# A change to a kernel

A Trainium2 kernel in raw Bass for eight cores. Each change is traced through the code before it is run; then its result is given, and at the end why.

## The inputs

From the reference program:

~~~python
D_MODEL = 1024
BATCH = 8
SEQ = 2048
DEPTH = 1
DEC_BATCH = 128
DEC_SEQ = 8
PAST_LEN = 16384
PAGE_SIZE = 128
MIX_WIDTH = D_MODEL
CONV_DIM = MIX_WIDTH // 2
CONV_GROUPS = 8
CONV_K = 3
HEADS_B = 8
HEAD_DIM_B = (MIX_WIDTH - CONV_DIM) // HEADS_B
CHUNK_DIM = HEADS_B * HEAD_DIM_B
CHUNK = 128
D_FF = ((8 * D_MODEL // 3 + 127) // 128) * 128
PLE_DIM = 256
IN_COLS = 3 * CONV_DIM + 2 * CHUNK_DIM
EPS = 1e-6
kernel_name = "hymba_conv_gmlp_macaron_step"
def setup_inputs(seed: int = 0) -> dict:
    key = jax.random.key(seed)
    ks = iter(jax.random.split(key, 40))
    f32 = jnp.float32
    def nrm(shape, scale):
        return jax.random.normal(next(ks), shape, f32) * scale
    def gain(shape):
        return 1.0 + 0.05 * jax.random.normal(next(ks), shape, f32)
    d = {}
    d["x_prompt"] = nrm((BATCH, SEQ, D_MODEL), 1.0)
    d["x_sample"] = nrm((DEC_BATCH, DEC_SEQ, D_MODEL), 1.0)
    d["p_prompt"] = nrm((DEPTH, BATCH, SEQ, PLE_DIM), 1.0)
    d["p_sample"] = nrm((DEPTH, DEC_BATCH, DEC_SEQ, PLE_DIM), 1.0)
    d["state_conv"] = nrm((DEPTH, DEC_BATCH, CONV_K - 1, CONV_DIM), 1.0)
    d["ffn1_pre_g"] = gain((DEPTH, D_MODEL))
    d["ffn1_post_g"] = gain((DEPTH, D_MODEL))
    d["ffn1_w_gate"] = nrm((DEPTH, D_MODEL, D_FF), D_MODEL ** -0.5)
    d["ffn1_w_up"] = nrm((DEPTH, D_MODEL, D_FF), D_MODEL ** -0.5)
    d["ffn1_w_down"] = nrm((DEPTH, D_FF, D_MODEL), D_FF ** -0.5)
    d["mix_pre_g"] = gain((DEPTH, D_MODEL))
    d["mix_post_g"] = gain((DEPTH, D_MODEL))
    d["w_in"] = nrm((DEPTH, D_MODEL, IN_COLS), D_MODEL ** -0.5)
    d["conv_w"] = nrm((DEPTH, CONV_K, CONV_DIM), CONV_K ** -0.5)
    d["v_norm_g"] = gain((DEPTH, HEADS_B, HEAD_DIM_B))
    d["w_s"] = nrm((DEPTH, HEADS_B, CHUNK, CHUNK), CHUNK ** -0.5)
    d["b_s"] = 1.0 + nrm((DEPTH, HEADS_B, CHUNK), 0.1)
    d["out_g_a"] = gain((DEPTH, CONV_DIM))
    d["out_g_b"] = gain((DEPTH, CHUNK_DIM))
    d["w_out"] = nrm((DEPTH, MIX_WIDTH, D_MODEL), MIX_WIDTH ** -0.5)
    d["ffn2_pre_g"] = gain((DEPTH, D_MODEL))
    d["ffn2_post_g"] = gain((DEPTH, D_MODEL))
    d["ffn2_w_gate"] = nrm((DEPTH, D_MODEL, D_FF), D_MODEL ** -0.5)
    d["ffn2_w_up"] = nrm((DEPTH, D_MODEL, D_FF), D_MODEL ** -0.5)
    d["ffn2_w_down"] = nrm((DEPTH, D_FF, D_MODEL), D_FF ** -0.5)
    d["ple_w_gate"] = nrm((DEPTH, D_MODEL, D_MODEL), D_MODEL ** -0.5)
    d["ple_w_proj"] = nrm((DEPTH, PLE_DIM, D_MODEL), PLE_DIM ** -0.5)
    d["ple_post_g"] = gain((DEPTH, D_MODEL))
    return d
~~~

## The kernel

This version passes the check below. Parts that the changes do not touch are left out, as marked.

~~~python
import numpy as np
import concourse.bass as bass
import concourse.mybir as mybir
from concourse.bass_utils import run_bass_kernel_spmd
F32 = mybir.dt.float32
BF16 = mybir.dt.bfloat16
AF = mybir.ActivationFunctionType
ALU = mybir.AluOpType
AX = mybir.AxisListType
NCORES = 8
D = 1024
FF = 2816
NFF = 22
SEQ = 2048
NSAMP = 128
NTOK = SEQ + NSAMP
WMAX = 1152
PLE = 256
EPS = 1e-6
NSLOT = 8
SLOT_EL = 4096
HALF = SLOT_EL // 2
NFILL = 44
# ... lines 24 to 27 left out
NGC = 32
F_GU = (0, 24)
F_DOWN = (11, 35)
# ... lines 31 to 36 stand in the diff
        self.known, self.at, self.n, self.step = known, {}, 0, step
    def up(self, *key):
        self.n += self.step
        self.at[key] = self.n
        return self.sem, self.step
    def done(self, *key):
        return self.sem, self.known[key] if self.known is not None else 1
    def all(self):
        return self.sem, self.known["all"] if self.known is not None else 1
class Pass:
    def __init__(self, idx, rows, tiles, sample):
# ... lines 48 to 53 stand in the diff
    def tile_of(self, b):
        return [ti for ti in range(self.nt) if b in self.blocks(ti)][0]
    def split(self, ti):
# ... lines 57 to 69 stand in the diff
]
D1, WO, D2 = range(3)
def turn_no(p, st, b):
    return (0, 27)[p] + st * PASSES[p].nb + b
def build_program(known):
    nc = bass.Bass("TRN2", target_bir_lowering=False)
    def din(name, shape):
        return nc.dram_tensor(name, list(shape), F32, kind="ExternalInput").ap()
    def dout(name, shape):
        return nc.dram_tensor(name, list(shape), F32, kind="ExternalOutput").ap()
    x_d = din("x", [NTOK, D])
    xT_d = din("xT", [128, 8 * NTOK])
    pT_d = din("pT", [128, 2, NTOK])
# ... lines 83 to 86 left out
    w_d = din("w", [NFILL, 128, SLOT_EL])
# ... lines 88 to 96 left out
    nT_t = nc.alloc_sbuf_tensor("nT", [128, 8, WMAX], BF16)
    big_t = nc.alloc_sbuf_tensor("big", [128, 2 * BIGF], BF16)
    ring_t = nc.alloc_sbuf_tensor("ring", [128, NSLOT, SLOT_EL], BF16)
    gain_t = nc.alloc_sbuf_tensor("gains", [128, 3, D], F32)
    zsc_t = nc.alloc_sbuf_tensor("zsc", [128, 2, D], F32)
    sg_t = nc.alloc_sbuf_tensor("sg", [128, 2, 512], F32)
    nbr_t = nc.alloc_sbuf_tensor("nbr", [128, 2, 8, 128], BF16)
# ... lines 104 to 108 left out
    st_t = nc.alloc_sbuf_tensor("st", [128, 16, 4], F32)
# ... lines 110 to 115 left out
    def tally(name, step=1):
        tallies[name] = t = Tally(nc, name, None if known is None else known[name], step)
        return t
    slot_in = [[tally("slot%d_%d" % (i, hf), 16) for hf in range(2)] for i in range(NSLOT)]
    gain_in = [tally("gain%d" % i, 16) for i in range(3)]
    turn_in = [tally("turn%d" % i, 16) for i in range(2)]
    h_in = [tally("h%d" % b, 16) for b in range(9)]
    xt_in = [[tally("xt%d_%d" % (i, c), 16) for c in range(2)] for i in range(3)]
# ... lines 124 to 126 left out
    pt_in = tally("pT", 16)
    small_out = tally("small", 16)
    vo_out = tally("vo", 16)
    y_out = [tally("y%d" % b, 16) for b in range(9)]
    pool_set = tally("pool_set")
    pe_xstat = tally("pe_xstat")
    pe_gu = tally("pe_gu")
    pe_tok = tally("pe_tok")
    pe_mix = tally("pe_mix")
    pe_stat = tally("pe_stat")
    pe_emb = tally("pe_emb")
# ... lines 138 to 144 left out
    dve_x = tally("dve_x")
    dve_gu = tally("dve_gu")
    dve_post = tally("dve_post")
    dve_pre = tally("dve_pre")
    dve_conv = tally("dve_conv")
    dve_mix = tally("dve_mix")
    dve_v = tally("dve_v")
# ... lines 152 to 157 stand in the diff
    def bank_ap(i):
        return ps[i // 2][:, 512 * (i % 2):512 * (i % 2) + 512]
    def bank_of(*key):
        return bank_ap(where(*key))
    def pair_of(*key):
        return ps[where(*key) // 2]
    bigf = big_t[:].bitcast(F32)
    hmid = big_t[:, 0:NFF * WMAX].rearrange("p (j s) -> p j s", j=NFF)
    ZR, YAB, MIXO = 0, 4608, 9216
    pT_v = bigf[:, 12672:12672 + 1152].bitcast(BF16).rearrange("p (k s) -> p k s", k=2)
# ... lines 168 to 189 left out
        return gain_t[:, i % 3, :]
    def gcol(i):
        return gc_t[:, i:i + 1]
# ... lines 193 to 199 stand in the diff
            return k8(bigf[:, 4096:6144].bitcast(BF16))
        return nT_t[:, :, c0:c0 + w]
    sg_flat = sg_t[:].rearrange("p a s -> p (a s)")
# ... lines 203 to 216 left out
    def h8(ap):
        return ap.rearrange("p (h d) -> p h d", h=8)
    def v_no(P, b):
# ... lines 220 to 232 stand in the diff
        free = [None] * 8
        def bank(key, freed):
            i = ring["n"] % 8
            ring["n"] += 1
            if free[i] is not None:
                pe.wait_ge(*free[i])
# ... lines 239 to 241 left out
        def pair(key, freed):
            i = (ring["n"] + 1) // 2 % 4
            ring["n"] = 2 * i + 2
            for j in (2 * i, 2 * i + 1):
                if free[j] is not None and (j % 2 == 0 or free[j] != free[j - 1]):
                    pe.wait_ge(*free[j])
            free[2 * i] = free[2 * i + 1] = freed
            place[key] = 2 * i
            return bank_ap(2 * i), bank_ap(2 * i + 1)
# ... lines 251 to 253 left out
        def x_stat(p, ti):
            c0, w = PASSES[p].tiles[ti]
            freed = act_x.done("ln", p, ti) if p == 1 and ti == 0 else dve_x.done("apply", p, ti, 7)
# ... lines 257 to 266 left out
        def gate_up(P, ffn):
            p = P.idx
            seen = set()
            for s, ti in P.gu_units(ffn):
                c0, w = P.tiles[ti]
                f = 44 * p + F_GU[ffn] + s
                for jj in range(2):
                    j = 2 * s + jj
                    wg = k8(slot(f)[:, 2048 * jj:2048 * jj + 1024])
# ... lines 276 to 282 stand in the diff
                    for k in range(8):
                        if ffn == 0 and ti not in seen:
                            pe.wait_ge(*dve_x.done("apply", p, ti, k))
                        ins = pe.matmul(out[:, 0:w], wg[:, k, :], nT_t[:, k, c0:c0 + w], start=(k == 0), stop=(k == 7))
                    seen.add(ti)
                    ins.then_inc(*pe_gu.up("g", p, ffn, j, ti))
                    out = bank(("u", p, ffn, j, ti), dve_gu.done(p, ffn, j, ti))
                    for k in range(8):
                        ins = pe.matmul(out[:, 0:w], wu[:, k, :], nT_t[:, k, c0:c0 + w], start=(k == 0), stop=(k == 7))
                    ins.then_inc(*pe_gu.up("u", p, ffn, j, ti))
                if p == 0 and ffn == 0 and (s, ti) == (2, 0):
                    x_stat(0, 2)
# ... lines 295 to 303 stand in the diff
                    for hf, out in enumerate(outs):
                        o = (k % 4) * 1024 + 512 * hf
                        ins = pe.matmul(out, lhs(k), slot(f0 + k // 4)[:, o:o + 512], start=(k == 0), stop=(k == nk - 1))
                    if k == nk - 1:
                        ins.then_inc(*pe_tok.up(*key))
                    elif k % 4 == 3:
                        ins.then_inc(*pe_tok.up("slot", f0 + k // 4))
                return
            for hf, out in enumerate(outs):
                for k in range(nk):
                    if first and hf == 0 and k % 4 == 0:
                        landed(f0 + k // 4)
                    o = (k % 4) * 1024 + 512 * hf
                    ins = pe.matmul(out, lhs(k), slot(f0 + k // 4)[:, o:o + 512], start=(k == 0), stop=(k == nk - 1))
# ... lines 318 to 329 stand in the diff
            out = bank((kind, p, ti, c), freed)
            if ti == 0 and c == 0:
                landed(44 * p + f)
# ... lines 333 to 336 left out
            ins.then_inc(*pe_mix.up(kind, p, ti, c))
# ... lines 338 to 388 left out
        def out_projection(P):
            p = P.idx
            for b in range(P.nb):
                outs = pair(("tok", p, WO, b), dve_post.done("scale", p, WO, b))
# ... lines 393 to 398 left out
        def gate(P, b, final):
            p = P.idx
            outs = pair(("gate", p, b), act_ple.done("sig", p, b))
# ... lines 402 to 404 left out
        def embed(P, b):
            p = P.idx
            outs = pair(("emb", p, b), dve_ple.done("prod half", 1, 7, 1) if (p, b) == (1, 7) else dve_ple.done("prod", p, b))
# ... lines 408 to 416 left out
        def gate_by_halves(P, b):
            p = P.idx
            outs = pair(("gate", p, b), act_ple.done("sig half", p, b, 1))
            pe.wait_ge(*turn_in[turn_no(p, D2, b) % 2].done(turn_no(p, D2, b)))
            for hf, out in enumerate(outs):
# ... lines 422 to 425 left out
                ins.then_inc(*pe_tok.up("gate half", p, b, hf))
        pe.wait_ge(*pool_set.done("ones"))
        warm_up(110)
        x_stat(0, 0)
        warm_up(70)
        x_stat(0, 1)
# ... lines 432 to 441 stand in the diff
                    for b in grp:
                        gate(P, b, b == 8)
                        if b == 3:
# ... lines 445 to 457 left out
    def act_program():
        act = nc.scalar
        def ladder(t, key, s, c, n):
            act.wait_ge(*t.done("sum", *key))
            act.activation(out=s[:, 1:2], in_=s[:, 0:1], func=AF.Ln, bias=c * EPS,
                           scale=c / n).then_inc(*t.up("ln", *key))
            act.wait_ge(*t.done("ln", *key))
            act.activation(out=s[:, 2:3], in_=s[:, 1:2], func=AF.Exp, scale=-0.5).then_inc(*t.up("rstd", *key))
        def x_square(p, ti):
            X = k8(XT[p, ti])
            sqt = x_sq_at(p, ti)
            for i in range(4):
# ... lines 470 to 473 left out
                elif i == 0:
                    act.wait_ge(*xt_in[ti][0].done(p))
                act.activation(out=sqt[:, 2 * i:2 * i + 2, :], in_=X[:, 2 * i:2 * i + 2, :],
                               func=AF.Square).then_inc(*act_x.up("sq", p, ti, i))
        def x_rstd(p, ti):
            w = PASSES[p].tiles[ti][1]
            src = bank_of("x", p, ti)[:, 0:w]
            dst = gain(NGAIN + GMPRE)[:, 0:512] if (p, ti) == (1, 0) else src
            act.wait_ge(*pe_xstat.done(p, ti))
            act.activation(out=dst, in_=src, func=AF.Ln, bias=EPS, scale=0.5).then_inc(*act_x.up("ln", p, ti))
            act.wait_ge(*act_x.done("ln", p, ti))
# ... lines 485 to 491 stand in the diff
                for jj in range(2):
                    j = 2 * s + jj
                    act.wait_ge(*pe_gu.done("g", p, ffn, j, ti))
                    if n % 2 in prior:
                        act.wait_ge(*dve_gu.done(*prior[n % 2]))
                    act.activation(out=sg_t[:, n % 2, 0:w], in_=bank_of("g", p, ffn, j, ti)[:, 0:w],
                                   func=AF.Silu).then_inc(*act_silu.up(p, ffn, j, ti))
# ... lines 499 to 505 left out
                    x_square(1, 1)
                if p == 1 and ffn == 0 and (s, ti) == (1, 0):
# ... lines 508 to 518 stand in the diff
            act.wait_ge(*pe_tok.done(p, st, b))
            act.activation(out=junk_of(b, j0), in_=k8(pair_of("tok", p, st, b)[:]), func=AF.Square,
                           accum_out=s[:, 0:1]).then_inc(*act_post.up("sum", p, st, b))
            ladder(act_post, (p, st, b), s, c, D)
        def pre(P, st, b):
            p = P.idx
            s = stat_pre[p, st, b]
            t = turn_no(p, st, b)
            act.wait_ge(*dve_post.done("h", p, st, b))
            if t >= 2:
                act.wait_ge(*turn_in[t % 2].done(t - 2))
            act.activation(out=nbr_t[:, t % 2, :, :], in_=h_t[:, b, :], func=AF.Square,
                           accum_out=s[:, 0:1]).then_inc(*act_pre.up("sum", p, st, b))
            ladder(act_pre, (p, st, b), s, 1.0, D)
        def stat_rstd(P, ti, half):
# ... lines 534 to 541 left out
            act.activation(out=dst, in_=bank_of("stat", p, ti, half)[:, 0:w], func=AF.Ln, bias=EPS,
                           scale=1.0).then_inc(*act_mix.up("ln", p, ti, half))
# ... lines 544 to 554 left out
        def mixer(P):
            p = P.idx
            for ti in range(P.nt):
# ... lines 558 to 568 left out
                for c in range(4):
                    act.wait_ge(*dve_conv.done("z", p, ti, c))
                    ins = act.activation(out=yab[:, c, c0:c0 + wp], in_=z[:, c, 2:2 + wp], func=AF.Copy,
                                         scale=gcol(CW + 8 + c))
# ... lines 573 to 640 left out
        def embedding_final(P):
# ... lines 642 to 654 left out
            for hf in range(2):
                cols = slice(512 * hf, 512 * hf + 512)
# ... lines 657 to 661 left out
            for hf in range(2):
                cols = slice(512 * hf, 512 * hf + 512)
# ... lines 664 to 666 left out
                if hf == 0:
                    act.wait_ge(*act_ple.done("sum half", p, 7, 0))
                    act.activation(out=q[:, 0:1], in_=q[:, 0:1], func=AF.Copy, bias=EPS,
                                   scale=1.0 / D).then_inc(*act_ple.up("mean half", p, 7))
            act.wait_ge(*act_ple.done("sum half", p, 7, 1))
            act.activation(out=q[:, 2:3], in_=q[:, 1:2], func=AF.Ln, bias=q[:, 0:1],
                           scale=1.0 / D).then_inc(*act_ple.up("ln", p, 7))
            act.wait_ge(*act_ple.done("ln", p, 7))
            act.activation(out=q[:, 3:4], in_=q[:, 2:3], func=AF.Exp, scale=-0.5).then_inc(*act_ple.up("rstd", p, 7))
        act.wait_ge(*pool_set.done("ones"))
        act.activation(out=st_t[:, 0, 0:1], in_=ones_t[:, 0:1], func=AF.Ln)
        for ti in range(2):
            x_square(0, ti)
            x_rstd(0, ti)
# ... lines 681 to 686 stand in the diff
            mixer(P)
            act.wait_ge(*vo_out.done(p))
            stat_rstd(P, P.nt - 1, 1)
            for b in range(P.nb):
                post(P, WO, b, 1.0, 0)
# ... lines 692 to 697 stand in the diff
                embedding_first(P)
            else:
                embedding_final(P)
# ... lines 701 to 703 left out
        for P in PASSES:
# ... lines 705 to 724 left out
    def zsc_owner(P, ti):
        b = P.nb - 1
        return b if b % 2 == ti % 2 else b - 1
    def dve_program():
# ... lines 729 to 731 left out
        def tt(out, in0, in1, op=ALU.mult):
            return dve.tensor_tensor(out=out, in0=in0, in1=in1, op=op)
        def x_apply(p, ti):
            c0, w = PASSES[p].tiles[ti]
            X = k8(XT[p, ti])
            r = gain(NGAIN + GMPRE)[:, 0:512] if (p, ti) == (1, 0) else bank_of("x", p, ti)
            dve.wait_ge(*act_x.done("rstd", p, ti))
            for k in range(8):
                stt(nT_t[:, k, c0:c0 + w], X[:, k, :], gcol(CG1 + k), r[:, 0:w]).then_inc(*dve_x.up("apply", p, ti, k))
        def rooms_free(j):
            for x in range(j * 576 // 1024, (j * 576 + 575) // 1024 + 1):
                if x < 4:
                    dve.wait_ge(*y_out[x].done(0, x))
                elif 8 <= x < 11:
# ... lines 746 to 756 stand in the diff
                        rooms_free(j)
# ... lines 758 to 776 stand in the diff
            s = stat_post[p, st, b]
            room = zsc_t[:, b % 2, :]
# ... lines 779 to 790 stand in the diff
            dve.wait_ge(*dve_post.done("scale", p, st, b))
            dve.wait_ge(*act_post.done("rstd", p, st, b))
            if st == D1:
                dve.wait_ge(*h_in[b].done(p, b))
            stt(h_t[:, b, :], room, s[:, 2:3], h_t[:, b, :], ALU.mult, ALU.add).then_inc(*dve_post.up("h", p, st, b))
        def pre(P, st, b):
            p = P.idx
            g = NGAIN * p + (GMPRE if st == D1 else G2PRE)
            t = turn_no(p, st, b)
            dve.wait_ge(*act_pre.done("rstd", p, st, b))
            if b == 0:
                dve.wait_ge(*gain_in[g % 3].done(g))
            stt(nbr_t[:, t % 2, :, :], k8(h_t[:, b, :]), stat_pre[p, st, b][:, 2:3],
                k8(gain(g))).then_inc(*dve_pre.up(p, st, b))
# ... lines 805 to 955 left out
        def embedding_final(P):
# ... lines 957 to 977 left out
            for hf, cols in enumerate(halves):
                dve.wait_ge(*dve_ple.done("zg half", p, 7, hf))
                ins = stt(gb_cols(7, cols), zg_of(7)[:, cols], stat_ple[p, 7][:, 3:4], h_t[:, 7, cols], ALU.mult, ALU.add)
                ins.then_inc(*dve_ple.up("y half", p, 7, hf))
        X = k8(XT[0, 0])
        for i in (1, 3):
            dve.wait_ge(*xt_in[0][i // 2].done(0))
            x2 = X[:, 2 * i:2 * i + 2, :]
            tt(x_sq_at(0, 0)[:, 2 * i:2 * i + 2, :], x2, x2).then_inc(*dve_x.up("sq", 0, 0, i))
        dve.wait_ge(*gcol_in.all())
        x_apply(0, 0)
# ... lines 989 to 994 stand in the diff
            mixer(P)
            norm_apply(P, P.nt - 1)
            for b in range(P.nb):
                post(P, WO, b, GMPOST)
# ... lines 999 to 1004 stand in the diff
            if P.idx == 0:
                embedding_first(P)
            else:
                embedding_final(P)
    def pool_program():
        pool = nc.gpsimd
        def freed(f):
            p, i = divmod(f, NFILL)
# ... lines 1013 to 1020 stand in the diff
                    pool.wait_ge(*pe_tok.done(p, (D1, D2)[ffn], nb - 1))
            if F_C <= i <= F_U and i != F_V:
# ... lines 1023 to 1049 stand in the diff
        set_up(pool.memset(ones_t[:], 1.0 / 512.0), "ones")
        set_up(pool.memset(mask_v, 1.0), "mask")
        set_up(pool.affine_select(out=mask_v, in_=mask_v, compare_op=ALU.is_ge, fill=0.0, base=0,
# ... lines 1053 to 1056 left out
        set_up(pool.affine_select(out=mbd3, in_=mbd3, compare_op=ALU.is_ge, fill=0.0, base=7,
                                  pattern=[[8, 16], [0, 8]], channel_multiplier=-1), "block high")
        set_up(pool.affine_select(out=mbd_v, in_=mbd_v, compare_op=ALU.is_ge, fill=0.0, base=0,
# ... lines 1060 to 1095 stand in the diff
            c0, w = PASSES[p].tiles[ti]
            o = 8 * (c0 if p == 0 else WMAX + c0)
            n = 8 * w // parts
            for i in range(parts):
                sp.dma_start(out=XT[p, ti][:, i * n:(i + 1) * n],
                             in_=xT_d[:, o + i * n:o + (i + 1) * n]).then_inc(*xt_in[ti][i].up(p))
        def x_load(p, b):
            r = PASSES[p].rows[b]
            sp.dma_start(out=h_t[:, b, :], in_=x_d[r:r + 128, :]).then_inc(*h_in[b].up(p, b))
# ... lines 1105 to 1107 left out
        def turn(p, st, b):
            t = turn_no(p, st, b)
            sp.wait_ge(*dve_pre.done(p, st, b))
            if t >= 1:
                sp.wait_ge(*turn_in[(t - 1) % 2].done(t - 1))
            sp.dma_start(out=nT_t[:, :, b * 128:(b + 1) * 128], in_=nbr_t[:, t % 2, :, :],
                         transpose=True).then_inc(*turn_in[t % 2].up(t))
        def store(P, b):
            r = P.rows[b]
            sp.wait_ge(*dve_ple.done("y", P.idx, b))
            sp.dma_start(out=y_d[r:r + 128, :], in_=gb(b)).then_inc(*y_out[b].up(P.idx, b))
# ... lines 1119 to 1128 stand in the diff
        for b in range(3):
            x_load(0, b)
        sp.dma_start(out=wst_v, in_=wsT_d).then_inc(*const_in.up("ws"))
        sp.dma_start(out=wss_v, in_=wsS_d).then_inc(*const_in.up("wss"))
        sp.dma_start(out=sct_t[:], in_=sc_d).then_inc(*const_in.up("sc"))
        for hf in range(2):
# ... lines 1135 to 1139 left out
        for P in PASSES:
# ... lines 1141 to 1209 left out
    def cols(v, n):
        return v.reshape(n, 128).T
# ... lines 1212 to 1274 left out
~~~

## The check

Each version is built for the chip and then run in the instruction-level simulator with its race detector on. The run must end, and the outputs must be finite and agree with the reference within bounds. A version can fail by a data race, a semaphore race, a deadlock, NaN or inf, wrong values, a read of memory that it has not written, or a refusal by the build. The simulator fills memory that was never written with NaN and refuses most reads of bytes that still belong to an earlier tile.

## Change 1, to the kernel above

~~~diff
--- before.py
+++ after.py
@@ -31,6 +31,13 @@
 F_C, F_H, F_V, F_B, F_U = 17, 18, 19, 20, 21
 F_OUT, F_GATE, F_EMB = 22, 41, 43
 ONE_HALF = (16, 40, 43)
+LAST_PAIR = NFF // 2 - 1
+SLOT = ([0, 1, 2, 3] * 2 + [0, 1, 2] + [3, 0, 1, 2, 4, 5] + [6, 7, 3, 0, 1, 2, 4]
+        + [5, 6, 7, 3] * 2 + [5, 6, 7] + [3, 5, 6, 7, 0, 1] + [2, 4, 1]
+        + [3, 5, 6, 7] * 2 + [3, 5, 6] + [7, 3, 5, 6, 2, 4] + [0, 1, 7, 3, 5, 6, 2]
+        + [4, 0, 1, 7] * 2 + [4, 0, 1] + [7, 4, 0, 1, 2, 3] + [5, 6, 3])
+WSUM = {(0, 0): (4, 5), (0, 1): (2, 4), (1, 0): (2, 4), (1, 1): (5, 6)}
+TSUM = {(0, 0): 6, (0, 1): 0, (1, 0): 0, (1, 1): 2}
 class Tally:
     def __init__(self, nc, name, known, step=1):
         self.sem = nc.alloc_semaphore(name)
@@ -48,6 +55,9 @@
         self.idx, self.rows, self.tiles, self.sample = idx, rows, tiles, sample
         self.nb, self.nt = len(rows), len(tiles)
         self.kept = len(rows) - 1
+        self.half = 64 * len(rows)
+        self.nsub = 2 if self.half > 512 else 1
+        self.sw = self.half // self.nsub
     def blocks(self, ti):
         c0, w = self.tiles[ti]
         return list(range(c0 // 128, (c0 + w) // 128))
@@ -57,13 +67,17 @@
         c0, w = self.tiles[ti]
         smp = self.sample is not None and self.sample in self.blocks(ti)
         return c0, w, (w - 128 if smp else w), smp
+    def heads(self, ffn):
+        return 2 if ffn else 3
     def gu_units(self, ffn):
-        heads = range(3)
         if self.idx == 0 and ffn == 0:
-            order = [(0, 0), (0, 1), (1, 0), (1, 1), (2, 0), (2, 1), (0, 2), (1, 2), (2, 2)]
-        else:
-            order = [(s, ti) for ti in range(self.nt) for s in heads]
-        return order + [(s, ti) for s in range(3, NFF // 2) for ti in range(self.nt)]
+            return [(0, 0), (0, 1), (1, 0), (1, 1), (2, 0), (2, 1), (0, 2), (1, 2), (2, 2)]
+        return [(s, ti) for ti in range(self.nt) for s in range(self.heads(ffn))]
+    def st_units(self, ffn):
+        return [(s, q) for s in range(self.heads(ffn), NFF // 2) for q in range(self.nsub)]
+    def cols(self, half, q):
+        o = half * self.half + q * self.sw
+        return slice(o, o + self.sw)
 PASSES = [
     Pass(0, [128 * b for b in range(8)] + [SEQ], [(0, 384), (384, 384), (768, 384)], 8),
     Pass(1, [1024 + 128 * b for b in range(8)], [(0, 512), (512, 512)], None),
@@ -152,6 +166,10 @@
     dve_norm = tally("dve_norm")
     dve_ple = tally("dve_ple")
     dve_const = tally("dve_const")
+    pe_st = tally("pe_st")
+    act_st = tally("act_st")
+    dve_st = tally("dve_st")
+    dve_sum = tally("dve_sum")
     place = {}
     def where(*key):
         return known["place"][key] if known is not None else 0
@@ -193,7 +211,34 @@
     def k8(ap):
         return ap.rearrange("p (k s) -> p k s", k=8)
     def slot(f):
-        return ring_t[:, f % NSLOT, :]
+        return ring_t[:, SLOT[f], HALF if f % NFILL == F_EMB else 0:]
+    def landings(f):
+        if f % NFILL == F_EMB:
+            return [slot_in[SLOT[f]][1]]
+        return slot_in[SLOT[f]][0:1 if f % NFILL in ONE_HALF else 2]
+    def halves_of(f):
+        v = slot(f).rearrange("p (j m h s) -> p m j h s", j=2, m=2, h=2)
+        return v[:, :, 0, 0, :], v[:, :, 1, 0, :], v[:, :, 0, 1, :], v[:, :, 1, 1, :]
+    def wsum(p, ffn, s, i):
+        r = ring_t[:, WSUM[p, ffn][s % 2], :]
+        return r[:, 1024 * (i - 1):1024 * i].rearrange("p (m s) -> p m s", m=2)
+    def tsum(P, ffn, i):
+        if i == 2:
+            return nT_t[:, 0:4, P.half:2 * P.half]
+        r = ring_t[:, TSUM[P.idx, ffn]:TSUM[P.idx, ffn] + 2, :].rearrange("p a s -> p (a s)")
+        o = {1: 0, 3: 1, 4: 2}[i] * 4 * P.half
+        return r[:, o:o + 4 * P.half].rearrange("p (k s) -> p k s", k=4)
+    nbr_f = nbr_t[:].rearrange("p a k s -> p (a k s)").bitcast(F32)
+    pT_f = bigf[:, 12672:12672 + 1152]
+    def partial(i, m, u, w):
+        if i == 1:
+            return zsc_t[:, 0, 512 * m:512 * m + w]
+        if i == 3:
+            return zsc_t[:, 1, 512 * m:512 * m + w]
+        return (nbr_f if u % 2 else pT_f)[:, 512 * m:512 * m + w]
+    CY, CZ, CX = 0, 4, 6
+    def st_bank(kind, m, u, n):
+        return CY + 2 * ((u + n) % 2) + m if kind == CY else kind + m
     def x_sq_at(p, ti):
         c0, w = PASSES[p].tiles[ti]
         if (p, ti) == (1, 0):
@@ -220,13 +265,6 @@
         return (0 if P.idx == 0 else 9) + b
     def sq_no(P, ti, half, c):
         return (0 if P.idx == 0 else 24) + 8 * ti + 4 * half + c
-    def silu_no(P, ffn):
-        n = 0
-        for p in PASSES:
-            for f in range(2):
-                if (p.idx, f) == (P.idx, ffn):
-                    return n
-                n += NFF * p.nt
     def pe_program():
         pe = nc.tensor
         ring = {"n": 0}
@@ -276,7 +314,7 @@
                     wu = k8(slot(f)[:, 2048 * jj + 1024:2048 * jj + 2048])
                     out = bank(("g", p, ffn, j, ti), act_silu.done(p, ffn, j, ti))
                     if ti == 0:
-                        pe.wait_ge(*slot_in[f % NSLOT][jj].done(f))
+                        pe.wait_ge(*landings(f)[jj].done(f))
                     if ffn == 1 and ti not in seen:
                         for b in P.blocks(ti):
                             pe.wait_ge(*turn_in[turn_no(p, WO, b) % 2].done(turn_no(p, WO, b)))
@@ -295,9 +333,64 @@
                 if p == 1 and ffn == 0 and (s, ti) == (1, 0):
                     x_stat(1, 1)
         def landed(f):
-            pe.wait_ge(*slot_in[f % NSLOT][0].done(f))
-            if f % NFILL not in ONE_HALF:
-                pe.wait_ge(*slot_in[f % NSLOT][1].done(f))
+            for t in landings(f):
+                pe.wait_ge(*t.done(f))
+        def seven_products(P, ffn):
+            p = P.idx
+            units = P.st_units(ffn)
+            n = len(units)
+            def part(u, i, m, bank, weight, k0, tokens, start):
+                s, q = units[u]
+                out = bank_ap(bank)[:, 0:P.sw]
+                for k in range(4):
+                    ins = pe.matmul(out, weight[:, m, 128 * k:128 * k + 128], tokens[:, k0 + k, :],
+                                    start=(start and k == 0), stop=(k == 3), skip_group_check=True)
+                ins.then_inc(*pe_st.up(p, ffn, s, q, i, m))
+            def finish(u):
+                s, q = units[u]
+                b = halves_of(44 * p + F_GU[ffn] + s)
+                for m in range(2):
+                    pe.wait_ge(*act_st.done(p, ffn, s, q, 3, m))
+                    part(u, 4, m, st_bank(CY, m, u, n), wsum(p, ffn, s, 4), 4, nT_t[:, :, P.cols(1, q)], False)
+                for m in range(2):
+                    pe.wait_ge(*dve_st.done(p, ffn, s, q, "c22", m))
+                    o = q * P.sw
+                    part(u, 3, m, st_bank(CZ, m, u, n), b[3], 0, tsum(P, ffn, 4)[:, :, o:o + P.sw], False)
+            def start_on(bank, freed):
+                if free[bank] is not None:
+                    pe.wait_ge(*free[bank])
+                free[bank] = freed
+                return bank
+            for u, (s, q) in enumerate(units):
+                f = 44 * p + F_GU[ffn] + s
+                b = halves_of(f)
+                lo, hi = P.cols(0, q), P.cols(1, q)
+                o = slice(q * P.sw, (q + 1) * P.sw)
+                if q == 0:
+                    landed(f)
+                for m in range(2):
+                    freed = act_st.done(p, ffn, s, q, "s21", 0) if m == 0 else dve_st.done(p, ffn, s, q, "h21", 0)
+                    part(u, 1, m, start_on(st_bank(CY, m, u, n), freed), b[0], 0, nT_t[:, :, lo], True)
+                if u:
+                    finish(u - 1)
+                for m in range(2):
+                    freed = dve_st.done(p, ffn, s, q, "c11", m)
+                    part(u, 2, m, start_on(st_bank(CX, m, u, n), freed), b[2], 4, nT_t[:, :, lo], True)
+                if u == 0:
+                    pe.wait_ge(*dve_sum.done("t", p, ffn, 4))
+                if q == 0:
+                    pe.wait_ge(*dve_sum.done("w", p, ffn, s, 4))
+                for m in range(2):
+                    pe.wait_ge(*act_st.done(p, ffn, s, q, 1, m))
+                    part(u, 6, m, st_bank(CY, m, u, n), wsum(p, ffn, s, 2), 0, tsum(P, ffn, 2)[:, :, o], False)
+                for m in range(2):
+                    freed = dve_st.done(p, ffn, s, q, "c12", m)
+                    part(u, 5, m, start_on(st_bank(CZ, m, u, n), freed), wsum(p, ffn, s, 1), 0, tsum(P, ffn, 1)[:, :, o], True)
+                for m in range(2):
+                    pe.wait_ge(*act_st.done(p, ffn, s, q, 2, m))
+                    part(u, 7, m, st_bank(CY, m, u, n), wsum(p, ffn, s, 3), 0, tsum(P, ffn, 3)[:, :, o], False)
+            finish(n - 1)
+            ring["n"] = 6
         def token_block(key, lhs, nk, f0, outs, first, final):
             if final:
                 for k in range(nk):
@@ -318,12 +411,27 @@
             ins.then_inc(*pe_tok.up(*key))
         def down(P, ffn):
             p, st = P.idx, (D1, D2)[ffn]
-            for b in range(P.nb):
-                outs = pair(("tok", p, st, b), dve_post.done("scale", p, st, b))
-                if b == P.blocks(P.tile_of(b))[0]:
-                    pe.wait_ge(*dve_gu.done(p, ffn, NFF - 1, P.tile_of(b)))
-                token_block((p, st, b), lambda k: hmid[:, k, b * 128:(b + 1) * 128], NFF, 44 * p + F_DOWN[ffn], outs,
-                            b == 0, b == P.nb - 1)
+            f0 = 44 * p + F_DOWN[ffn]
+            outs = {}
+            for i in range(6):
+                landed(f0 + i)
+                if i == 0:
+                    pe.wait_ge(*dve_st.done(p, ffn, LAST_PAIR - 2, P.nsub - 1, "h12", 0))
+                if i == 4:
+                    pe.wait_ge(*dve_st.done(p, ffn, LAST_PAIR, P.nsub - 1, "h12", 0))
+                for b in range(3):
+                    if i == 0:
+                        outs[b] = pair(("tok", p, st, b), dve_post.done("scale", p, st, b))
+                    for hf, out in enumerate(outs[b]):
+                        for k in range(4 * i, min(4 * i + 4, NFF)):
+                            o = (k % 4) * 1024 + 512 * hf
+                            ins = pe.matmul(out, hmid[:, k, b * 128:(b + 1) * 128], slot(f0 + i)[:, o:o + 512],
+                                            start=(k == 0), stop=(k == NFF - 1), skip_group_check=True)
+                    if i == 5:
+                        ins.then_inc(*pe_tok.up(p, st, b))
+            for b in range(3, P.nb):
+                out = pair(("tok", p, st, b), dve_post.done("scale", p, st, b))
+                token_block((p, st, b), lambda k: hmid[:, k, b * 128:(b + 1) * 128], NFF, f0, out, False, b == P.nb - 1)
         def project(P, kind, f, ti, c, freed):
             p = P.idx
             c0, w = P.tiles[ti]
@@ -432,10 +540,12 @@
         warm_up(16)
         for P in PASSES:
             gate_up(P, 0)
+            seven_products(P, 0)
             down(P, 0)
             mixer(P)
             out_projection(P)
             gate_up(P, 1)
+            seven_products(P, 1)
             down(P, 1)
             if P.idx == 0:
                 for grp in ((0, 1, 2), (3, 4, 5), (6, 7, 8)):
@@ -485,7 +595,7 @@
             act.activation(out=dst, in_=dst, func=AF.Exp, scale=-0.5).then_inc(*act_x.up("rstd", p, ti))
         def gate_up(P, ffn):
             p = P.idx
-            n = silu_no(P, ffn)
+            n = 0
             prior = {}
             for s, ti in P.gu_units(ffn):
                 w = P.tiles[ti][1]
@@ -508,11 +618,48 @@
                     x_rstd(1, 1)
                 if ffn == 1 and (s, ti) == (0, 0):
                     pre(P, WO, P.nb - 1)
-        stat = {"n": 0}
-        def next_stat():
-            s = st_t[:, stat["n"] % 16, :]
-            stat["n"] += 1
-            return s
+        def seven_products(P, ffn):
+            p, w = P.idx, P.sw
+            units = P.st_units(ffn)
+            n = len(units)
+            def take(u, i, src, m):
+                s, q = units[u]
+                act.wait_ge(*pe_st.done(p, ffn, s, q, src, m))
+                if u >= (2 if i == 2 else 1):
+                    act.wait_ge(*dve_st.done(p, ffn, *units[u - (2 if i == 2 else 1)], {1: "h11", 2: "h12", 3: "h22"}[i], 0))
+                act.activation(out=partial(i, m, u, w), in_=bank_ap(st_bank(CY, m, u, n))[:, 0:w],
+                               func=AF.Copy).then_inc(*act_st.up(p, ffn, s, q, i, m))
+            def silu_sum(u, i, c):
+                s, q = units[u]
+                act.wait_ge(*dve_st.done(p, ffn, s, q, "c" + c, 0))
+                act.activation(out=partial(i, 0, u, w), in_=partial(i, 0, u, w),
+                               func=AF.Silu).then_inc(*act_st.up(p, ffn, s, q, "s" + c, 0))
+            def silu_bank(u):
+                s, q = units[u]
+                act.wait_ge(*pe_st.done(p, ffn, s, q, 4, 0))
+                if u >= 2:
+                    act.wait_ge(*dve_st.done(p, ffn, *units[u - 2], "h21", 0))
+                else:
+                    act.wait_ge(*dve_gu.done(p, ffn, 2 * P.heads(ffn) - 1, P.nt - 1))
+                act.activation(out=sg_t[:, u % 2, 0:w], in_=bank_ap(st_bank(CY, 0, u, n))[:, 0:w],
+                               func=AF.Silu).then_inc(*act_st.up(p, ffn, s, q, "s21", 0))
+            if (p, ffn) == (1, 0):
+                for b in (4, 5):
+                    act.wait_ge(*y_out[b].done(0, b))
+            for u in range(n + 1):
+                if u < n:
+                    for m in range(2):
+                        take(u, 1, 1, m)
+                if u:
+                    silu_sum(u - 1, 3, "22")
+                    silu_bank(u - 1)
+                    silu_sum(u - 1, 2, "12")
+                if u < n:
+                    for m in range(2):
+                        take(u, 2, 6, m)
+                    silu_sum(u, 1, "11")
+                    for m in range(2):
+                        take(u, 3, 7, m)
         def post(P, st, b, c, j0):
             p = P.idx
             s = stat_post[p, st, b]
@@ -681,6 +828,7 @@
         for P in PASSES:
             p = P.idx
             gate_up(P, 0)
+            seven_products(P, 0)
             for b in range(P.nb):
                 post(P, D1, b, 4.0, 14)
                 pre(P, D1, b)
@@ -692,6 +840,7 @@
                 if b >= 1:
                     pre(P, WO, b - 1)
             gate_up(P, 1)
+            seven_products(P, 1)
             for b in range(P.nb):
                 post(P, D2, b, 4.0, 0)
             if p == 0:
@@ -746,11 +895,19 @@
                     dve.wait_ge(*y_out[x - 2].done(0, x - 2))
         def gate_up(P, ffn):
             p = P.idx
-            n = silu_no(P, ffn)
+            n = 0
             for s, ti in P.gu_units(ffn):
                 c0, w = P.tiles[ti]
+                if (s, ti) == (1, P.nt - 1):
+                    token_sum(P, ffn, 1)
+                    token_sum(P, ffn, 3)
+                    for i in (1, 3, 2, 4):
+                        weight_sum(P, ffn, P.heads(ffn), i)
                 for jj in range(2):
                     j = 2 * s + jj
+                    if (s, ti, jj) == (P.heads(ffn) - 1, P.nt - 1, 1):
+                        token_sum(P, ffn, 2)
+                        token_sum(P, ffn, 4)
                     dve.wait_ge(*act_silu.done(p, ffn, j, ti))
                     dve.wait_ge(*pe_gu.done("u", p, ffn, j, ti))
                     if p == 1 and ffn == 0 and ti == 0:
@@ -758,19 +915,108 @@
                     tt(hmid[:, j, c0:c0 + w], bank_of("u", p, ffn, j, ti)[:, 0:w],
                        sg_t[:, n % 2, 0:w]).then_inc(*dve_gu.up(p, ffn, j, ti))
                     n += 1
-                    if p == 0 and ffn == 0 and (s, ti, jj) == (8, 0, 0):
+                if p == 0 and ffn == 0 and (s, ti) == (2, 0):
+                    x_apply(0, 2)
+                if p == 1 and ffn == 0 and (s, ti) == (1, 0):
+                    x_apply(1, 1)
+                if ffn == 1 and (s, ti) == (0, 0):
+                    pre(P, WO, P.nb - 1)
+        def token_sum(P, ffn, i):
+            p, h = P.idx, P.half
+            a11, a12 = nT_t[:, 0:4, 0:h], nT_t[:, 4:8, 0:h]
+            a21, a22 = nT_t[:, 0:4, h:2 * h], nT_t[:, 4:8, h:2 * h]
+            t = [None] + [tsum(P, ffn, k) for k in (1, 2, 3, 4)]
+            if i == 1:
+                if ffn == 0:
+                    dve.wait_ge(*dve_x.done("apply", p, P.nt - 1, 7))
+                else:
+                    for b in range(P.nb):
+                        dve.wait_ge(*turn_in[turn_no(p, WO, b) % 2].done(turn_no(p, WO, b)))
+                    dve.wait_ge(*pe_tok.done(p, WO, P.nb - 1))
+                if (p, ffn) == (1, 0):
+                    dve.wait_ge(*pe_emb.done(0, 8))
+                tt(t[1], a21, a22, ALU.add).then_inc(*dve_sum.up("t", p, ffn, 1))
+            if i == 3:
+                tt(t[3], a11, a21, ALU.subtract).then_inc(*dve_sum.up("t", p, ffn, 3))
+            if i == 2:
+                dve.wait_ge(*dve_sum.done("t", p, ffn, 3))
+                dve.wait_ge(*pe_gu.done("u", p, ffn, 2 * P.heads(ffn) - 1, P.nt - 1))
+                tt(t[2], t[1], a11, ALU.subtract).then_inc(*dve_sum.up("t", p, ffn, 2))
+            if i == 4:
+                dve.wait_ge(*dve_sum.done("t", p, ffn, 2))
+                tt(t[4], a12, t[2], ALU.subtract).then_inc(*dve_sum.up("t", p, ffn, 4))
+        def weight_sum(P, ffn, s, i):
+            p = P.idx
+            f = 44 * p + F_GU[ffn] + s
+            b11, b12, b21, b22 = halves_of(f)
+            t = [None] + [wsum(p, ffn, s, k) for k in (1, 2, 3, 4)]
+            if i == 1:
+                for land in landings(f):
+                    dve.wait_ge(*land.done(f))
+                if s - 2 >= P.heads(ffn):
+                    dve.wait_ge(*pe_st.done(p, ffn, s - 2, P.nsub - 1, 4, 1))
+                tt(t[1], b12, b11, ALU.subtract).then_inc(*dve_sum.up("w", p, ffn, s, 1))
+            if i == 3:
+                tt(t[3], b22, b12, ALU.subtract).then_inc(*dve_sum.up("w", p, ffn, s, 3))
+            if i == 2:
+                dve.wait_ge(*dve_sum.done("w", p, ffn, s, 1))
+                tt(t[2], b22, t[1], ALU.subtract).then_inc(*dve_sum.up("w", p, ffn, s, 2))
+            if i == 4:
+                dve.wait_ge(*dve_sum.done("w", p, ffn, s, 2))
+                tt(t[4], b21, t[2], ALU.subtract).then_inc(*dve_sum.up("w", p, ffn, s, 4))
+        def seven_products(P, ffn):
+            p, w = P.idx, P.sw
+            units = P.st_units(ffn)
+            n = len(units)
+            def total(u, i, src, kind, c, m):
+                s, q = units[u]
+                dve.wait_ge(*act_st.done(p, ffn, s, q, i, m))
+                dve.wait_ge(*pe_st.done(p, ffn, s, q, src, m))
+                tt(partial(i, m, u, w), bank_ap(st_bank(kind, m, u, n))[:, 0:w], partial(i, m, u, w),
+                   ALU.add).then_inc(*dve_st.up(p, ffn, s, q, "c" + c, m))
+            def hidden(u, i, c):
+                s, q = units[u]
+                half, j = int(c[0]) - 1, 2 * s + int(c[1]) - 1
+                dve.wait_ge(*act_st.done(p, ffn, s, q, "s" + c, 0))
+                if c == "21":
+                    dve.wait_ge(*pe_st.done(p, ffn, s, q, 4, 1))
+                    a, b = bank_ap(st_bank(CY, 1, u, n))[:, 0:w], sg_t[:, u % 2, 0:w]
+                else:
+                    dve.wait_ge(*dve_st.done(p, ffn, s, q, "c" + c, 1))
+                    a, b = partial(i, 1, u, w), partial(i, 0, u, w)
+                tt(hmid[:, j, P.cols(half, q)], a, b).then_inc(*dve_st.up(p, ffn, s, q, "h" + c, 0))
+            for u in range(n + 1):
+                if u:
+                    for m in range(2):
+                        total(u - 1, 3, 5, CZ, "22", m)
+                    hidden(u - 1, 3, "22")
+                    hidden(u - 1, 0, "21")
+                    for m in range(2):
+                        total(u - 1, 2, 3, CZ, "12", m)
+                if u < n:
+                    s, q = units[u]
+                    if s < LAST_PAIR and q == 0:
+                        weight_sum(P, ffn, s + 1, 1)
+                        weight_sum(P, ffn, s + 1, 3)
+                    if (p, ffn, s, q) == (0, 0, 8, 0):
                         dve.wait_ge(*pool_set.done("masks"))
                         dve.wait_ge(*const_in.all())
                         tt(wmT_t[:], wst_v, mask_v.unsqueeze(1).broadcast_to([128, 8, 128]))
                         tt(wmTs_t[:].rearrange("p h (q t) -> p h q t", q=16),
                            wss_v.unsqueeze(2).broadcast_to([128, 8, 16, 8]),
                            mbd3.unsqueeze(1).broadcast_to([128, 8, 16, 8])).then_inc(*dve_const.up("wms"))
-                if p == 0 and ffn == 0 and (s, ti) == (2, 0):
-                    x_apply(0, 2)
-                if p == 1 and ffn == 0 and (s, ti) == (1, 0):
-                    x_apply(1, 1)
-                if ffn == 1 and (s, ti) == (0, 0):
-                    pre(P, WO, P.nb - 1)
+                    for m in range(2):
+                        total(u, 1, 2, CX, "11", m)
+                if u:
+                    hidden(u - 1, 2, "12")
+                if u < n:
+                    if s < LAST_PAIR and q == P.nsub - 1:
+                        weight_sum(P, ffn, s + 1, 2)
+                        weight_sum(P, ffn, s + 1, 4)
+                    if p == 1 and ffn == 0:
+                        rooms_free(2 * s)
+                        rooms_free(2 * s + 1)
+                    hidden(u, 1, "11")
         def post(P, st, b, gi):
             p = P.idx
             g = NGAIN * p + gi
@@ -779,12 +1025,10 @@
             dve.wait_ge(*act_post.done("sum", p, st, b))
             if b == 0:
                 dve.wait_ge(*gain_in[g % 3].done(g))
-            if st == D1 and p == 1 and b < 2:
-                dve.wait_ge(*y_out[4 + b].done(0, 4 + b))
+            if st in (D1, D2) and b < 2:
+                dve.wait_ge(*dve_st.done(p, (0, None, 1)[st], LAST_PAIR, P.nsub - 1, "h12", 0))
             if st == WO and b < 2:
                 dve.wait_ge(*dve_norm.done(p, max(ti for ti in range(P.nt) if ti % 2 == b)))
-            if st == D2 and b < 2:
-                dve.wait_ge(*dve_post.done("h", p, WO, zsc_owner(P, b)))
             if b >= 2:
                 dve.wait_ge(*dve_post.done("h", p, st, b - 2))
             tt(room, pair_of("tok", p, st, b)[:], gain(g)).then_inc(*dve_post.up("scale", p, st, b))
@@ -989,6 +1233,7 @@
         x_apply(0, 1)
         for P in PASSES:
             gate_up(P, 0)
+            seven_products(P, 0)
             for b in range(P.nb):
                 post(P, D1, b, G1POST)
                 pre(P, D1, b)
@@ -999,6 +1244,7 @@
                 if b >= 1:
                     pre(P, WO, b - 1)
             gate_up(P, 1)
+            seven_products(P, 1)
             for b in range(P.nb):
                 post(P, D2, b, G2POST)
                 cast(P, b)
@@ -1013,8 +1259,11 @@
             P = PASSES[p]
             nt, nb = P.nt, P.nb
             for ffn in range(2):
-                if F_GU[ffn] <= i < F_GU[ffn] + 11:
-                    pool.wait_ge(*pe_gu.done("u", p, ffn, 2 * (i - F_GU[ffn]) + 1, nt - 1))
+                s = i - F_GU[ffn]
+                if 0 <= s < P.heads(ffn):
+                    pool.wait_ge(*pe_gu.done("u", p, ffn, 2 * s + 1, nt - 1))
+                if P.heads(ffn) <= s <= LAST_PAIR:
+                    pool.wait_ge(*pe_st.done(p, ffn, s, P.nsub - 1, 3, 1))
                 if F_DOWN[ffn] <= i < F_DOWN[ffn] + 5:
                     pool.wait_ge(*pe_tok.done("slot", f))
                 if i == F_DOWN[ffn] + 5:
@@ -1023,27 +1272,20 @@
                 pool.wait_ge(*pe_mix.done({F_C: "c", F_H: "h", F_B: "b", F_U: "u"}[i], p, nt - 1, 3))
             if i == F_V:
                 pool.wait_ge(*pe_mix.done("v", p, nb - 1))
-            if i in (F_OUT, F_GATE):
-                pool.wait_ge(*pe_tok.done("slot", f))
-            if i == F_OUT + 1:
-                pool.wait_ge(*pe_tok.done(p, WO, nb - 1))
-            if i == F_GATE + 1:
-                pool.wait_ge(*pe_tok.done("gate", p, nb - 1))
-            if i == F_EMB:
-                pool.wait_ge(*pe_emb.done(p, nb - 1))
-        def landed(f):
-            pool.wait_ge(*slot_in[f % NSLOT][0].done(f))
-            if f % NFILL not in ONE_HALF:
-                pool.wait_ge(*slot_in[f % NSLOT][1].done(f))
-        def fill(f):
-            if f >= NSLOT:
-                freed(f - NSLOT)
+        def sums_done(p, ffn):
+            pool.wait_ge(*pe_st.done(p, ffn, LAST_PAIR, PASSES[p].nsub - 1, 3, 1))
+        def fill(f, prior=None):
+            if prior is not None:
+                freed(prior)
             if f >= 3:
-                landed(f - 3)
-            for hf in range(1 if f % NFILL in ONE_HALF else 2):
+                for t in landings(f - 3):
+                    pool.wait_ge(*t.done(f - 3))
+            for hf, t in enumerate(landings(f)):
                 o = HALF * hf
-                pool.dma_start(out=slot(f)[:, o:o + HALF],
-                               in_=w_d[f % NFILL, :, o:o + HALF]).then_inc(*slot_in[f % NSLOT][hf].up(f))
+                pool.dma_start(out=slot(f)[:, o:o + HALF], in_=w_d[f % NFILL, :, o:o + HALF]).then_inc(*t.up(f))
+        def turned(p, st):
+            t = turn_no(p, st, PASSES[p].nb - 1)
+            pool.wait_ge(*turn_in[t % 2].done(t))
         def set_up(ins, key):
             ins.then_inc(*pool_set.up(key))
             pool.wait_ge(*pool_set.done(key))
@@ -1060,36 +1302,48 @@
                                   pattern=[[1, 128]], channel_multiplier=-1), "masks")
         set_up(pool.memset(carry_t[:], 0.0), "carry")
         pool.wait_ge(*xt_in[0][1].done(0))
-        for f in range(19):
+        for f in range(4):
             fill(f)
         for P in PASSES:
             p = P.idx
             f0 = 44 * p
-            if p == 1:
-                for f in range(52, 63):
-                    fill(f)
-            t = turn_no(p, D1, P.nb - 1)
-            pool.wait_ge(*turn_in[t % 2].done(t))
-            for f in range(f0 + 19, f0 + 28):
-                fill(f)
-            pool.wait_ge(*vo_out.done(p))
-            pool.wait_ge(*dve_pre.done(p, WO, P.nb - 1))
-            for i, r0 in enumerate((0, SEQ) if p == 0 else (1024,)):
-                n = 128 if i else 1024
-                pool.dma_start(out=pT_v[:, :, i * 1024:i * 1024 + n],
-                               in_=pT_d[:, :, r0:r0 + n]).then_inc(*pt_in.up(p, i))
-            t = turn_no(p, WO, P.nb - 1)
-            pool.wait_ge(*turn_in[t % 2].done(t))
-            for f in range(f0 + 28, f0 + 44):
-                fill(f)
-            if p == 0:
-                t = turn_no(p, D2, P.nb - 1)
-                pool.wait_ge(*turn_in[t % 2].done(t))
-                for f in range(44, 47):
-                    fill(f)
-                pool.wait_ge(*xt_in[1][0].done(1))
-                for f in range(47, 52):
-                    fill(f)
+            for ffn in range(2):
+                g0, d0 = f0 + F_GU[ffn], f0 + F_DOWN[ffn]
+                if (p, ffn) == (1, 0):
+                    turned(0, D2)
+                    for i in range(3):
+                        fill(g0 + i, F_DOWN[1] + i)
+                    pool.wait_ge(*xt_in[1][0].done(1))
+                    fill(g0 + 3, F_DOWN[1] + 3)
+                if ffn == 1:
+                    turned(p, WO)
+                for i in range(4, 11):
+                    fill(g0 + i, g0 + i - 4)
+                for i in range(4):
+                    fill(d0 + i, g0 + 7 + i)
+                sums_done(p, ffn)
+                fill(d0 + 4)
+                fill(d0 + 5)
+                if ffn == 0:
+                    fill(f0 + F_C)
+                    fill(f0 + F_H)
+                    turned(p, D1)
+                    for i in range(5):
+                        fill(f0 + F_V + i, d0 + i)
+                    g0 = f0 + F_GU[1]
+                    fill(g0, d0 + 5)
+                    fill(g0 + 1, f0 + F_C)
+                    fill(g0 + 2, f0 + F_H)
+                    fill(g0 + 3, f0 + F_V)
+                    continue
+                for i in range(2):
+                    fill(f0 + F_GATE + i)
+                fill(f0 + F_EMB)
+                pool.wait_ge(*dve_st.done(p, 1, LAST_PAIR, P.nsub - 1, "h12", 0))
+                for i, r0 in enumerate((0, SEQ) if p == 0 else (1024,)):
+                    n = 128 if i else 1024
+                    pool.dma_start(out=pT_v[:, :, i * 1024:i * 1024 + n],
+                                   in_=pT_d[:, :, r0:r0 + n]).then_inc(*pt_in.up(p, i))
     def sp_program():
         sp = nc.sync
         def xt_load(p, ti, parts=1):
@@ -1119,10 +1373,10 @@
         xt_load(0, 0, 2)
         sp.dma_start(out=gc_t[:], in_=gcol_d).then_inc(*gcol_in.up("gc"))
         xt_load(0, 1)
-        sp.wait_ge(*slot_in[0][1].done(0))
+        sp.wait_ge(*landings(0)[1].done(0))
         xt_load(0, 2)
-        for hf in range(2):
-            sp.wait_ge(*slot_in[3][hf].done(3))
+        for t in landings(3):
+            sp.wait_ge(*t.done(3))
         sp.wait_ge(*dve_x.done("apply", 0, 2, 7))
         gain_load(0)
         gain_load(1)
~~~

### Trace

1. The hunks, in diff order.
 - `SLOT`, `WSUM`, `TSUM`: a ring-slot table for 88 fills, and slots for weight and token sums.
 - `Pass`: `half`, `nsub`, `sw`, `heads`, shortened `gu_units`, `st_units`, `cols`.
 - Four tallies: `pe_st`, `act_st`, `dve_st`, `dve_sum`.
 - Views: `landings`, `halves_of`, `wsum`, `tsum`, `partial` (in `zsc`, `nbr`, the pT area), `st_bank`.
 - PE: `landed`, `seven_products` on banks 0 to 7, and a `down` that interleaves blocks 0 to 2.
 - ACT and DVE: `seven_products`, sums, moved mask products, changed `post` waits.
 - Pool: a new fill order with explicit `prior`. SP: `landings`.

2. Table length: 8+3 (gate/up), 6, 7, 11, 6, 3 gives 44; the second half is 8+3, 6, 7, 11, 6, 3, again 44. Every `f` from 0 to 87 is indexed.

3. Does every `prior` name the fill that held the same slot?
 - Pass 0: fills 4..10 reuse slots 0,1,2,3,0,1,2 of fills 0..6. Down 11..14 take 3,0,1,2 from 7..10. Fills 19..23 take 3,0,1,2,4 from 11..15. Fills 24..27 take 5,6,7,3 from 16,17,18,19. Fills 35..38 take 3,5,6,7 from 31..34.
 - Pass 1: 44..47 take 3,5,6,7 from 35..38; 55..58 take 7,3,5,6 from 51..54; 63..67 take 7,3,5,6,2 from 55..59; 68..71 take 4,0,1,7 from 60,61,62,63; 79..82 take 7,4,0,1 from 75..78.
 All match.

4. Fills without `prior`. In pass 0 the first FFN's sums sit in slots 4,5 and 6,7; fills 15 to 18 land there after `sums_done`, which waits for product 3, m=1, of pair 10, the last product `finish` issues. The second FFN uses 0,1 and 2,4; fills 39, 40, 41, 42 follow the same wait. Fill 43 takes the upper half of slot 1, and 40 is in `ONE_HALF`, so the halves and tallies are disjoint. Pass 1 repeats this with 0,1,2,4 and then 2,3,5,6.

5. Are sums written over live weights? `token_sum` i=1 waits for `pe_tok.done(p, WO, P.nb - 1)` in the second FFN, after PE's mixer and out-projection. In pass 1's first FFN it waits for `pe_emb.done(0, 8)`, after the last gate and embedding there. `weight_sum` follows on DVE. For reuse, i=1 waits for product 4 of pair s-2, the last reader of that set in PE order. DVE's own reads of a weight slot are covered too: PE waits `"w", ..., 4` before product 6, and Pool's `freed` waits for product 3.

6. Sizes. Pass 0: half 576, two sub-widths of 288. Pass 1: 512, one of 512. Three token sums take 3*4*576 = 6912 of 8192 elements. Four weight sums take exactly 4096. A partial reaches 512+512 = 1024 floats, inside zsc's 1024, nbr's 1024 and pT's 1152. A bank holds 512 fp32, so one output fits.

7. Algebra. DVE forms S1=a21+a22, S3=a11-a21, S2=S1-a11, S4=a12-S2; T1=b12-b11, T3=b22-b12, T2=b22-T1, T4=b21-T2. CY accumulates P1, P6, P7, P4; ACT copies out P1, U2 and U3. CX holds P2, so c11=P1+P2. CZ holds P5, so c22=U3+P5; adding P3 gives c12=U2+P5+P3. CY ends as U3+a22(b21-T2)=c21. `halves_of` splits (j,m,h,s), matching `wg` at 2048*jj and `wu` 1024 later. The identity holds.

8. S2 overwrites a21 in place. Is a21 still read? `token_sum` i=2 waits for S3 and for the last head `pe_gu` "u"; later products use only a11, a12, a22 and sums. The placement at the last jj does not starve PE: the earlier multiplies have been issued.

9. PSUM sharing. Product 6 waits `act_st` 1, product 7 waits 2, product 4 waits 3, each per m; product 3 waits c22 on its bank. Reuse goes through `free`: s21 for CY m=0, h21 for m=1, c12 for CZ, c11 for CX. The Trainium skill says a matmul without `first_mm` adds where the bit is set and that a synchronised mid-group read is allowed; the later groups have `start` false on bits set by P1 or P5. At the end 2n-1 is odd, so the last CY is banks 2,3; `ring["n"] = 6` begins `down` on 6,7, then 0,1, then 2,3, with waits on `free`.

10. Cycle hunt, u=0: PE issues P1, P2, P6 after copy 1, P5, P7 after copy 2. ACT's copy 2 needs P6; s11 needs c11 (P1 copy, P2); copy 3 needs P7. No cycle. Middle u: PE's `finish(u-1)` needs copy 3 and c22 of u-1. DVE begins iteration u with c22, needing P5. ACT begins with copy 1 of u, needing P1, issued before `finish`, and h11(u-1), at the end of DVE's previous trip. DVE's `weight_sum(s+1,1)` needs product 4 of s-1, already waited for by h21. T4 of s is made in the previous pair. Last trip: c22, h22, h21, c12, h12, then `finish(n-1)` closes. It drains.

11. Same-engine hazards. The Trainium skill warns that DVE's drain does not make a read-after-write safe. `hidden` waits for `"c" + c, 1`; T2, T4, S2, S4 wait on their producers. ACT's in-place Silu waits for the c total, which itself waited for the copy.

12. Partials against other users. The two `y_out` waits removed from `post` move to ACT before its first copy (b = 4, 5). nbr is used from u=1, after PE waited for every turn. `post` b<2 waits for the last h12, the final `dve_st` increment. Pool's pT load waits for the same h12. The sg slots wait on h21 of u-2, or on the last `dve_gu`.

13. `down`: i=0 waits h12 of pair 8, covering j up to 17; i=0..3 reads k up to 15. i=4 waits for pair 10. Block columns are all complete since h12 is last.

14. Masks: the products are issued at pair 8 before any hidden write of j=16, earlier than the old place, which followed one write of j=16. Where `mask_v` and `wst_v` lie is in lines left out; an overlap with the pT, zsc or nbr partials cannot be settled.

15. Operands: each `tensor_tensor` has at most one PSUM input, and Pool touches no PSUM. `rooms_free` runs before h11 of each pair.

16. No printed line yields a fault. Left open are the bf16 rounding of sums such as S4 against an unseen bound, and the unseen views. The riskiest access is the in-place S2, closed by the `pe_gu.done("u", ...)` wait. The forecast is a pass.

Verdict before the run: it passes the check (chance of passing: 72 in 100).

### Result

The version passed the check. It also gave the right result on a Trainium2 chip.

## Why change 1 passed

A near version failed with a data race:

~~~text
RaceCondition: Single-core race (core 0)
WRITE(big) without proper synchronization with prior op READ(big) that updates y6 to 16, but this WRITE only waited on y6 >= 0. The prior op is SDMA packets on HWDGE queue of SP (qSPDynamicHW) engines 0,1,2,3,4,5,6,7,8,9,10,11,12,13,14,15 (#65 on engine 0).
Prior Instruction I-14732 :  SP DMACopy out=[dt.float32@y_set+786432:[[1024, 128], [1, 1024]]] in=[dt.float32@big_set+8192:[[13824, 128], [1, 1024]]] queue=qSPDynamicHW mode=Copy oob_is_err=True cce_op=AluOpType.bypass single_packet=False ant_dge_precooked=True  update:S[y6]+=16
[cut]
~~~

From that version to this one:

~~~diff
--- before.py
+++ after.py
@@ -990,7 +990,4 @@
                     for m in range(2):
                         total(u - 1, 3, 5, CZ, "22", m)
-                    if p == 1 and ffn == 0:
-                        rooms_free(2 * units[u - 1][0])
-                        rooms_free(2 * units[u - 1][0] + 1)
                     hidden(u - 1, 3, "22")
                     hidden(u - 1, 0, "21")
@@ -1017,4 +1014,7 @@
                         weight_sum(P, ffn, s + 1, 2)
                         weight_sum(P, ffn, s + 1, 4)
+                    if p == 1 and ffn == 0:
+                        rooms_free(2 * s)
+                        rooms_free(2 * s + 1)
                     hidden(u, 1, "11")
         def post(P, st, b, gi):
~~~

The easiest place to break is pass 1's first FFN, where `hmid` overwrites parts of `big` that pass 0's stores still read. In the old kernel `rooms_free(j)` stood before tile 0's multiply of each j, the first write of that column; `gate_up` now covers only j = 0 to 5. From pair 3 on, `hidden` writes each pair in the order 11, 22, 21, 12, with `hidden(u, 1, "11")` at the end of trip u and the rest in trip u+1. The lines that keep it right are `rooms_free(2 * s)` and `rooms_free(2 * s + 1)` before that first write.

The near version called `rooms_free` only before `hidden(u - 1, 3, "22")`, after h11 had already written. Its message fits exactly. The store reads from float 8192 of a row, which is room 8, guarded by `y_out[x - 2]`, so y6. Column j holds 576 floats. j = 14 starts at 8064 and h11 of pair 7 writes 512 bf16, floats 8064 to 8319, across 8192. j = 13 ends at 8063, so nothing earlier had waited on y6: "waited on y6 >= 0". The writing instruction is cut from the message, but the repair moves only these waits, and the only DVE writes they cross are h11 and the c22 totals, which go to `zsc`. Pair 7's h11 is the only one of these writes that touches room 8, since j = 16 starts at float 9216, in room 9. The rule is the detector's, from the message: a DVE write must wait for the store that still reads those bytes. How the near version behaves on a chip was not run.

The trace in hindsight. The forecast was right. Step 15 touched the deciding place in one sentence, "`rooms_free` runs before h11 of each pair", without showing that h11 is the pair's first write or which stores it guards. Step 16 ranked the in-place S2 above it. Step 10 is false at "Last trip: c22, h22, h21, c12, h12, then `finish(n-1)` closes": `finish(n - 1)` issues product 4, which h21 waits for, and product 3, which c12 waits for. So product 4 comes before h21, and product 3, which itself waits for c22, comes before c12. Slot tables, sizes and bank numbers recount correctly. Step 14 rested on left-out lines for `mask_v` and `wst_v`; step 12's turn waits partly do. The passing check settles both for the simulator, and the bf16 rounding bound; the chip run gave right values.

To carry over. When a loop is software-pipelined so that one unit's writes straddle two trips, find the first write of each unit in issue order and check that the wait freeing its bytes stands before it, by computing the byte range against the buffer's earlier readers.
